# Multi-layer trunk: rotary attention, retention, gated merge, squared-ReLU MLP

A Trainium2 kernel in raw Bass, and a series of changes to it. Each change is traced through the code, then its result is given.

The kernel runs `DEPTH` layers over a transposed activation `x` of `KT` 128-row tiles, with each engine's whole program written in its own block. The sync engine streams weight units into `raw`; the scalar and vector engines split each unit into `w_hi` and `w_lo`, and the tensor engine multiplies the split operands as three matmuls into PSUM banks such as `pj`, `sc`, `pt`, `yo` and `rb`. The scalar and vector engines evacuate the banks, apply norms, rotary factors, gates and activations, and hand tiles back; GpSimd multiplies evacuated tiles by the rotary cosines. Nothing orders the engines except counting semaphores: `landed`, `hi_done` and `lo_done` for weights, `mm_done` and `bank_free` for banks, and one semaphore for each intermediate. Several counts start with a credit, such as `MM_CREDIT`, and their waits add the same constant.

## The inputs

The reference program's inputs, by name, type and shape:

~~~text
x: float32 [1, 512, 1024]
mix_norm: float32 [2, 1024]
w_in: float32 [2, 1024, 9728]
w_a: float32 [2, 512, 1024]
w_b: float32 [2, 1024, 1024]
w_o: float32 [2, 1024, 1024]
ffn_norm: float32 [2, 1024]
w_up: float32 [2, 1024, 4096]
w_down: float32 [2, 4096, 1024]
final_norm: float32 [1024]
~~~

## The kernel

This version passes the check below. Parts that the changes do not touch are left out, as marked.

~~~python
from contextlib import ExitStack
import concourse.bass as bass
from concourse import mybir
P = 128
F32 = mybir.dt.float32
F32R = mybir.dt.float32r
BF16 = mybir.dt.bfloat16
ALU = mybir.AluOpType
ACT = mybir.ActivationFunctionType
EPS = 1e-6
HALVES = (slice(0, 1024), slice(1024, 2048))
SHUFFLE = [(i + 8 if i < 8 else i - 8) if i < 16 else i for i in range(32)]
UNIT_CREDIT = 4
MM_CREDIT = 4
BANK_CREDIT = 1
WARM = 14
def trunk(nc, a):
    S = a["x"].shape[1]
    D = a["x"].shape[2]
    DEPTH = a["w_in"].shape[0]
    KT = D // P
    TB = S // P
    FF = a["w_up"].shape[2]
    GROUPS, PAIRS = 3, 4
    DH = 64
    A_W = GROUPS * PAIRS * P
    HEADS = 2 * PAIRS
    RH, RV = 4, 256
    AW = PAIRS * P
    KA = AW // P
    CH = FF // D
    COL_QR = 3 * A_W
    COL_VR = COL_QR + 2 * RH * P
    COL_GR = COL_VR + RH * RV
    COL_GA = COL_GR + RH * RV
    COL_GB = COL_GA + D
    V_U, P_U, G_U, O_U, M_U = 2, 6, 4, 2, 8
# ... lines 38 to 42 left out
    LU = M0 + CH * M_U
    LQ = LU - P0
    with ExitStack() as ctx:
        def sb(name, shape, dt):
            return ctx.enter_context(nc.sbuf_tensor(name, shape, dt))
        def ps(name, cols):
            return ctx.enter_context(nc.psum_tensor(name, [P, cols], F32))
        def sem(name):
            return ctx.enter_context(nc.semaphore(name))
# ... lines 52 to 83 left out
        def at(scope, name, shape, dt):
            off = top.get(scope, zone0)
            n = 2 if dt == BF16 else 4
            for d in shape[1:]:
                n *= d
            top[scope] = off + -(-n // 32) * 32
            return nc.alloc_sbuf_tensor_at(name, shape, dt, offset=off)
# ... lines 91 to 121 left out
        z_hi = at("G", "z_hi", [P, KT, S], F32R)
        z_lo = at("G", "z_lo", [P, KT, S], F32R)
        pad = top["G"]
        y_hi = at("G", "y_hi", [P, KA, S], F32R)
        y_lo = at("G", "y_lo", [P, KA, S], F32R)
        sB = at("G", "sB", [P, 2, S], F32)
        top["G"] += 9216
        sA = at("G", "sA", [P, 2, S], F32)
        u_hi, u_lo = z_hi, z_lo
        top["N"] = pad
        ssum = at("N", "ssum", [P, S], F32)
        sq = at("N", "sq", [P, 2, S], F32)
        diag = at("N", "diag", [P, TB, P], F32)
        hn = at("N", "hn", [P, 2, S], F32)
        relu = at("N", "relu", [P, 2, S], F32)
        relu2 = at("N", "relu2", [P, 2, S], F32)
        x_nat = at("X", "x_nat", [P, TB, D], F32)
        stage = at("Y", "stage", [P, TB, D], F32)
        for k_, v_ in top.items():
            assert v_ <= nc.sbuf_usable_end, (k_, v_, nc.sbuf_usable_end)
        pj = [ps(f"pj{i}", S) for i in range(2)]
        sc = ps("sc", 2 * S)
        pt = ps("pt", 2 * S)
        yo = ps("yo", S)
        rb = ps("rb", S)
        sigR = [qkR[:, 0, :], prob[:, 0, :]]
        sqR = [qkR[:, 1, :], prob[:, 1, :]]
        root = prob[:, 1, :]
        xbank = [sc[:, 0:S], sc[:, S:2 * S], pt[:, 0:S], pt[:, S:2 * S]]
        tbank = [yo[:], rb[:], pj[0][:], pj[1][:]]
        fbank = [xbank[0:2], xbank[2:4], [yo[:], pj[0][:]], [pj[1][:], rb[:]]]
        vbanks = [xbank, [yo[:], pj[0][:], pj[1][:], rb[:]], xbank]
        gains_in = sem("gains_in")
        mask_in = sem("mask_in")
        ident_in = sem("ident_in")
        tables_in = sem("tables_in")
        tables_done = sem("tables_done")
        const_set = sem("const_set")
        X_PIECES = ((0, 1), (1, 2), (2, 4), (4, 6), (6, 8))
        x_in = [sem(f"x_in{i}") for i in range(len(X_PIECES))]
# ... lines 162 to 181 left out
        spread_done = sem("spread_done")
        rstd_all_done = sem("rstd_all_done")
        rstd_sent = sem("rstd_sent")
        rstd_res = sem("rstd_res")
        total_done = sem("total_done")
        mean_sq = sem("mean_sq")
        hn_done = sem("hn_done")
        h_hi_done = sem("h_hi_done")
        h_ready = sem("h_ready")
        v_done = sem("v_done")
        v_out = sem("v_out")
        rot_swap = sem("rot_swap")
        rot_sin = sem("rot_sin")
        rot_cos = sem("rot_cos")
        rot_out = sem("rot_out")
        att_qk = sem("att_qk")
        att_masked = sem("att_masked")
        att_exp = sem("att_exp")
        att_turned = sem("att_turned")
# ... lines 201 to 239 left out
        relu_scaled = sem("relu_scaled")
        split_hi = sem("split_hi")
        split_done = sem("split_done")
        merged = sem("merged")
        m_hi_done = sem("m_hi_done")
        m_ready = sem("m_ready")
        relu2_done = sem("relu2_done")
        u_hi_done = sem("u_hi_done")
        u_ready = sem("u_ready")
        f_turned = sem("f_turned")
        f_staged = [sem(f"f_staged{i}") for i in range(2)]
        out_done = sem("out_done")
        st0 = [sum(S - P * i for i in range(j)) for j in range(TB)]
        ST_ORDER = (0, 1, 2, 3)
        ST_BANK = (0, 0, 0, S - P)
        def score_bank(j):
            return (sc, pt)[j % 2]
        def keys(side, j):
            return slice(2 * P, 4 * P) if side else slice(0 if j >= 1 else P, 2 * P)
        def by_residue(v):
            return v.rearrange("p (m r) -> p r m", r=4)
        block = ctx.enter_context(nc.Block())
# ... lines 262 to 270 left out
        rstd_scratch = nc.dram_tensor("rstd_scratch", [S, 1], F32, kind="Internal").ap()
        scratch = nc.dram_tensor("stats_scratch", [S, 2 * 2], F32, kind="Internal").ap()
        x_scratch = nc.dram_tensor("x_scratch", [P, KT, S], F32, kind="Internal").ap()
        row_scratch = nc.dram_tensor("row_scratch", [2 * 2, S], F32, kind="Internal").ap()
        @block.sync
        def _(sp):
            def x_piece(i):
                c = slice(X_PIECES[i][0] * P, X_PIECES[i][1] * P)
                sp.dma_start(x_nat[:, :, c], a["x"].rearrange("b (t p) d -> p (b t) d", p=P)[:, :, c]).then_inc(x_in[i], 16)
            x_piece(0)
            def load(n, halves, opens=None):
                for i, (dst, src) in enumerate(halves):
                    sp.wait_ge(lo_done, (n - 1) * 2 + i + 1 + UNIT_CREDIT)
                    if opens and i == 0:
                        sp.sem_inc(opens, 1)
                    sp.dma_start(dst, src).then_inc(landed[i], 16)
            def pair(v, *ts):
                d = raw[:].rearrange("p (o k c) -> p o k c", o=2, c=P)
                return [(d[:, o], v[:, :, t, :]) for o, t in enumerate(ts)]
            def cols(v, t):
                d = raw[:].rearrange("p (k c) -> p k c", k=KT)
                return [(d[:, m:m + 4, :], v[:, m:m + 4, t, :]) for m in (0, 4)]
            def half_unit(n, v, t):
                d = raw[:].rearrange("p (k c) -> p k c", k=KT)
                sp.wait_ge(lo_done, (n - 1) * 2 + 1 + UNIT_CREDIT)
                sp.dma_start(d[:, 0:KA, :], v[:, 0:KA, t, :]).then_inc(landed[0], 16)
                sp.wait_ge(lo_done, (n - 1) * 2 + 2 + UNIT_CREDIT)
                sp.sem_inc(landed[1], 16)
            for l in range(0, DEPTH):
# ... lines 300 to 318 left out
                def residues_of_rstd():
                    sp.wait_ge(rstd_done, l + 1)
                    sp.dma_start(rstd_scratch.rearrange("(b p) c -> p b c", p=P), rstd[:, 0:TB].unsqueeze(2),
                                 allow_slow_non_contiguous=True).then_inc(rstd_sent, 16)
                    sp.wait_ge(rstd_sent, l * 16 + 16)
                    sp.dma_start(rstd[:, TB:2 * TB], rstd_scratch.rearrange("(p r) c -> p (r c)", r=TB)).then_inc(rstd_res, 16)
                def x_out():
                    sp.wait_ge(h_ready, (2 * l + 1) * KT)
                    sp.dma_start(x_scratch, x[:]).then_inc(x_spilled, 16)
                def x_again():
                    sp.wait_ge(y_done, (l + 1) * PAIRS + 1)
                    sp.wait_ge(x_spilled, l * 16 + 16)
                    sp.dma_start(x[:], x_scratch).then_inc(x_back, 16)
# ... lines 332 to 338 left out
                def first_four(n, v, i):
                    loads = [(n + g, v[l], PAIRS * g + i, PAIRS * (GROUPS + g) + i) for g in range(GROUPS)]
                    return loads + [(n + 3, v[l], COL_QR // P + i, COL_QR // P + RH + i)]
                def load_pair(n, v, t0, t1, opens=None):
                    load(n, pair(v, t0, t1), opens)
# ... lines 344 to 366 left out
                for i in range(0, PAIRS - 1):
                    J = l * PAIRS + i
# ... lines 369 to 402 left out
            for b in range(TB):
                for i in range(2):
                    c = slice(i * S, (i + 1) * S)
                    sp.wait_ge(f_staged[i], b + 1)
                    sp.dma_start(out_v[b][:, c], stage[:, b, c]).then_inc(out_done, 16)
            sp.wait_ge(out_done, 16 * 2 * TB)
        @block.scalar
        def _(act):
# ... lines 411 to 414 left out
            def hi_halves(n, s):
                for i, c in enumerate(HALVES):
                    act.wait_ge(landed[i], n * 16 + 16)
                    nc.scalar.copy(w_hi[s][:, c], raw[:, c]).then_inc(hi_done, 1)
            def ahead(l, base, per, i, u):
                n = l * LU + base + i * per + u + 1
                if n == 1 or n == DEPTH * LU:
                    return
                act.wait_ge(mm_done, n * 2 - 2 + MM_CREDIT)
                hi_halves(n, (u + 1) % 2)
            def banks(l, base, per, i, u):
                return l * LQ + base - P0 + i * per + u
            def square(J, k):
                if k >= 2:
                    act.wait_ge(sum_done, J * (KT - 1) + max(k - 2, 1))
                nc.scalar.activation(sq[:, k % 2, :], x[:, k, :], ACT.Square).then_inc(sq_done, 1)
            def split(J, k):
                act.wait_ge(hn_done, J * KT + k + 1)
                nc.scalar.copy(h_hi[:, k, :], hn[:, k % 2, :]).then_inc(h_hi_done, 1)
            def rms(i):
                act.wait_ge(mean_done, i + 1)
                nc.scalar.activation(std[:], rb[:, 0:TB], ACT.Sqrt, bias=eps[:]).then_inc(std_done, 1)
            def x_copy(k):
                act.wait_ge(x_turned, k + 1)
                nc.scalar.copy(x[:, k, :], tbank[k % 4]).then_inc(x_init, 1)
            def x_square(k):
                act.wait_ge(x_init, k + 1)
                square(0, k)
            def hi_half(n, i):
                act.wait_ge(landed[i], n * 16 + 16)
                nc.scalar.copy(w_hi[n % 2][:, HALVES[i]], raw[:, HALVES[i]]).then_inc(hi_done, 1)
            x_copy(0)
            act.wait_ge(first_in[0], 16)
            nc.scalar.copy(w_hi[0][:, 0:512], raw[:, 0:512]).then_inc(first_hi, 1)
            split(0, 0)
            x_copy(1)
            act.wait_ge(first_in[1], 16)
            nc.scalar.copy(w_hi[0][:, 512:1024], raw[:, 512:1024]).then_inc(hi_done, 1)
            split(0, 1)
            x_square(0)
# ... lines 455 to 461 left out
                    x_copy(k + 1)
                if k == 3:
                    hi_half(1, 0)
                if k == 5:
                    hi_half(1, 1)
            x_square(KT - 1)
            for l in range(0, DEPTH):
                ahead(l, V0, V_U, 0, 0)
                ahead(l, V0, V_U, 0, 1)
                rms(l)
                for g in range(0, GROUPS - 1):
                    if g > 0:
                        ahead(l, V0, V_U, g, 1)
                    ahead(l, V0, V_U, g, 2)
                ahead(l, V0, V_U, GROUPS - 1, 1)
                def rot_in(i, u, o):
                    t = 2 * u + o
                    act.wait_ge(mm_done, (l * LU + P0 + i * P_U + u) * 2 + o + 1 + MM_CREDIT)
                    act.wait_ge(rot_out, (l * PAIRS + i) * 8 + t + 1)
                    if u < GROUPS:
                        nc.scalar.copy(rot[:], pj[o][:]).then_inc(bank_free[o], 1)
                    else:
                        nc.scalar.copy(rot[:], pj[o][:])
                        nc.scalar.copy(swp[0:64, :], pj[o][64:128, :])
                        nc.scalar.copy(swp[64:128, :], pj[o][0:64, :]).then_inc(bank_free[o], 1)
                def exp(J, j):
                    for hh in range(2):
                        for side in range(2):
                            act.wait_ge(att_masked, (J * 4 + j) * 4 + 2 * hh + side + 1)
                            c, at_ = keys(side, j), side * TB + j
                            nc.scalar.activation(probs[j % 2][:, hh, c], probs[j % 2][:, hh, c], ACT.Exp, scale=-1.0,
                                                 bias=stats[:, at_, 0, hh:hh + 1],
                                                 accum_out=stats[:, at_, 1, hh:hh + 1]).then_inc(att_exp, 1)
                def probT_out(J, j):
                    act.wait_ge(att_turned, J * 4 + j + 1)
# ... lines 497 to 503 left out
                def share_power(J):
                    act.wait_ge(share_diff, J * 3 + 3)
                    nc.scalar.activation(shares[:, 0:16], shares[:, 0:16], ACT.Exp).then_inc(share_exp, 1)
                def rows_copy(J):
                    act.wait_ge(rows_turned, J + 1)
                    nc.scalar.copy(rows, yo[0:2 * 2 * TB, 0:P]).then_inc(rows_out, 1)
                def vR_out(i, o):
                    act.wait_ge(mm_done, (l * LU + P0 + i * P_U + 4) * 2 + o + 1 + MM_CREDIT)
# ... lines 512 to 519 left out
                def key_high(J, o):
                    act.wait_ge(rot_out, J * 8 + 6 + o + 1 + 1)
                    act.wait_ge(x_spilled, l * 16 + 16)
                    nc.scalar.copy(qkR_hi[:, o, :], qkR[:, o, :]).then_inc(key_hi, 1)
                def st_high(J, j):
                    act.wait_ge(st_out, J * TB + ST_ORDER.index(j) + 1 + 1)
                    w = S - j * P
                    nc.scalar.copy(ST_hi[:, st0[j]:st0[j] + w], swp[:, 0:w]).then_inc(st_hi, 1)
                def ret_square(J, e):
                    act.wait_ge(ret_out, J * 2 + e + 1)
                    nc.scalar.activation(sqR[e], rb[:], ACT.Square).then_inc(ret_sq, 1)
                def gate_sig(i, o):
                    act.wait_ge(bank_free[o], banks(l, P0, P_U, i, 6) + BANK_CREDIT)
                    nc.scalar.activation(sigR[o], silu[:, o, :], ACT.Sigmoid).then_inc(g_sigmoid, 1)
                def ret_hi(J):
                    act.wait_ge(ret_sum, J + 1)
                    nc.scalar.copy(square_hi[:], sqR[0]).then_inc(ret_sum_hi, 1)
                def ret_root(J):
                    act.wait_ge(ret_mean, J + 1)
                    nc.scalar.activation(root, rb[:], ACT.Sqrt, bias=eps[:], scale=1.0 / RV).then_inc(ret_std, 1)
                def attend(i):
                    J = l * PAIRS + i
# ... lines 542 to 566 left out
                for i in range(0, PAIRS - 1):
                    J = l * PAIRS + i
# ... lines 569 to 593 left out
                def split_z(ks):
                    for k in ks:
                        nc.scalar.copy(z_hi[:, k, :], z[:, k, :]).then_inc(split_hi, 1)
                def gate(p, u, o):
                    act.wait_ge(bank_free[o], l * LQ + G0 - P0 + p * G_U + u + 1 + BANK_CREDIT)
                    dst = (sA, sB)[u]
                    nc.scalar.activation(dst[:, o, :], dst[:, o, :], ACT.Sigmoid).then_inc(gate_sigmoid, 1)
                def y_split(j):
                    act.wait_ge(y_done, l * PAIRS + j + 1 + 1)
                    nc.scalar.copy(y_hi[:, j, :], y[:, j, :]).then_inc(y_hi_done, 1)
# ... lines 604 to 625 left out
                def added(u, o, count):
                    act.wait_ge(bank_free[o], count + BANK_CREDIT)
# ... lines 628 to 633 left out
                def relu_out(c, u, o):
                    act.wait_ge(mm_done, (l * LU + M0 + c * M_U + u) * 2 + o + 1 + MM_CREDIT)
                    nc.scalar.activation(relu[:, o, :], pj[o][:], ACT.Relu).then_inc(bank_free[o], 1)
                def u_split(c, u, o):
                    t = 2 * u + o if u < 8 else 8 + o
                    act.wait_ge(relu2_done, (l * CH + c) * 8 + t + 1)
                    nc.scalar.copy(u_hi[:, t % 8, :], relu2[:, o, :]).then_inc(u_hi_done, 1)
                def up(c, u):
                    ahead(l, M0, M_U, c, u)
                    for o in range(2):
                        relu_out(c, u, o)
                        u_split(c, u, o)
# ... lines 646 to 649 left out
                u_split(0, 0, 1)
                for c in range(0, CH - 1):
                    for u in (1, 2, 3):
                        up(c, u)
                    for u in (4, 5, 6, 7):
                        ahead(l, M0, M_U, c, u)
                    up(c, 8)
                for u in (1, 2, 3):
                    up(CH - 1, u)
                for u in (4, 5, 6, 7):
                    ahead(l, M0, M_U, CH - 1, u)
                    for o in range(2):
                        added(u, o, l * LQ + M0 - P0 + (CH - 1) * M_U + u + 1)
                        square(2 * l + 2, 2 * (u - 4) + o)
                        if l < DEPTH - 1:
                            split(2 * l + 2, 2 * (u - 4) + o)
            rms(DEPTH)
            act.wait_ge(rstd_done, DEPTH + 1)
            for b in range(TB):
                act.wait_ge(f_turned, b + 1)
                nc.scalar.activation(stage[:, b, 0:S], fbank[b][0], ACT.Copy,
                                     scale=rstd[:, b:b + 1]).then_inc(f_staged[0], 1)
        @block.gpsimd
        def _(pool):
            nc.gpsimd.memset(ones[:], 1.0).then_inc(const_set, 1)
            nc.gpsimd.memset(inv_d[:], 1.0 / D).then_inc(const_set, 1)
            nc.gpsimd.memset(eps[:], EPS).then_inc(const_set, 1)
            nc.gpsimd.memset(shares[:], 0.0).then_inc(const_set, 1)
            for l in range(0, DEPTH):
                for i in range(0, PAIRS):
                    J = l * PAIRS + i
                    q = l * LQ + i * P_U
                    for u in range(4):
                        for o in range(2):
                            pool.wait_ge(bank_free[o], q + u + 1 + BANK_CREDIT)
                            pool.wait_ge(rot_out, J * 8 + 2 * u + o + 1)
                            pool.wait_ge(tables_done, l + 1)
                            nc.gpsimd.tensor_tensor(rcos[:], rot[:], cosA if u < 3 else cosR,
                                                    ALU.mult).then_inc(rot_cos, 1)
        @block.vector
        def _(dve):
# ... lines 691 to 700 left out
            def lo_half(n, s, i):
                c = HALVES[i]
                dve.wait_ge(hi_done, n * 2 + i + 1)
                nc.vector.tensor_tensor(w_lo[s][:, c], raw[:, c], w_hi[s][:, c], ALU.subtract).then_inc(lo_done, 1)
            def lo(n, s):
                for i in range(2):
                    lo_half(n, s, i)
            def scale(J, k, g):
                if k >= 2:
                    dve.wait_ge(h_ready, J * KT + k - 1)
                nc.vector.tensor_scalar(hn[:, k % 2, :], x[:, k, :], g[:, k:k + 1], None,
                                        ALU.mult).then_inc(hn_done, 1)
            def add_square(J, k):
                dve.wait_ge(sq_done, J * KT + k + 1)
                if k > 1:
                    dve.wait_ge(sum_done, J * (KT - 1) + k - 1)
                nc.vector.tensor_tensor(ssum[:], sq[:, 0, :] if k == 1 else ssum[:], sq[:, k % 2, :],
                                        ALU.add).then_inc(sum_done, 1)
            def split(J, k):
                dve.wait_ge(h_hi_done, J * KT + k + 1)
                nc.vector.tensor_tensor(h_lo[:, k, :], hn[:, k % 2, :], h_hi[:, k, :],
                                        ALU.subtract).then_inc(h_ready, 1)
            def scale_and_split(J, k, g):
                scale(J, k, g)
                if k >= 1:
                    add_square(J, k)
                split(J, k)
            def scale_in_place(J, k, g):
                dve.wait_ge(sq_done, J * KT + k + 1)
                nc.vector.tensor_scalar(x[:, k, :], x[:, k, :], g[:, k:k + 1], None, ALU.mult).then_inc(hn_done, 1)
            def rms(i):
                dve.wait_ge(std_done, i + 1)
                nc.vector.reciprocal(rstd[:, 0:TB], std[:]).then_inc(rstd_done, 1)
                dve.wait_ge(rstd_done, i + 1)
            def rms_diag(l):
                for b in range(TB):
                    mm = nc.vector.tensor_scalar(diag[:, b, :], ident[:], rstd[:, b:b + 1], None, ALU.mult)
                mm.then_inc(diag_done, 1)
            def rms_spread(l):
                dve.wait_ge(spread_done, l + 1)
                nc.vector.tensor_copy(rstd_all[:], rb[:]).then_inc(rstd_all_done, 1)
                dve.wait_ge(rstd_all_done, 2 * l + 1)
            def rms_squared(l):
                dve.wait_ge(total_done, l + 1)
                nc.vector.tensor_scalar(rstd_all[:], rb[:], 1.0 / D, EPS, ALU.mult, ALU.add).then_inc(mean_sq, 1)
                dve.wait_ge(mean_sq, l + 1)
                nc.vector.reciprocal(rstd_all[:], rstd_all[:]).then_inc(rstd_all_done, 1)
                dve.wait_ge(rstd_all_done, 2 * l + 2)
            def x_scale(k):
                dve.wait_ge(x_init, k + 1)
                scale(0, k, gains[:, 0, :])
# ... lines 752 to 757 left out
            x_scale(1)
            dve.wait_ge(hi_done, 1)
            nc.vector.tensor_tensor(w_lo[0][:, 512:1024], raw[:, 512:1024], w_hi[0][:, 512:1024],
                                    ALU.subtract).then_inc(lo_done, 1)
            split(0, 1)
            x_scale(2)
            lo_half(0, 0, 1)
            for k in range(2, KT):
                split(0, k)
                if k >= 3:
                    add_square(0, k - 2)
                if k + 1 < KT:
                    x_scale(k + 1)
                if k == 3:
                    lo_half(1, 1, 0)
                if k == 5:
                    lo_half(1, 1, 1)
            add_square(0, KT - 2)
            add_square(0, KT - 1)
            dve.wait_ge(ident_in, 16)
            dve.wait_ge(mask_in, 16)
            for l in range(0, DEPTH):
                nc.vector.tensor_scalar(gain[:].rearrange("p w k -> p (w k)"),
                                        gains[:, l * 2 + 1:l * 2 + 3, :].rearrange("p w k -> p (w k)"), 1.0, None,
                                        ALU.mult).then_inc(gain_set, 1)
                if l > 0:
                    lo(l * LU + V0 + 1, 1)
                lo(l * LU + V0 + 2, 0)
                rms(l)
                rms_diag(l)
                for g in range(GROUPS):
                    if g > 0:
                        lo(l * LU + V0 + g * V_U + 2, 0)
                    for b in range(TB):
# ... lines 792 to 798 left out
                        nc.vector.tensor_scalar(vA[:, b, g * AW:(g + 1) * AW], vbanks[g][b],
                                                rstd[:, at_:at_ + 1], None, ALU.mult).then_inc(v_out, 1)
                    if g < GROUPS - 1:
                        lo(l * LU + V0 + g * V_U + 3, 1)
# ... lines 803 to 807 left out
                def rotary(i, u, o):
                    t = 2 * u + o
                    J = l * PAIRS + i
# ... lines 811 to 817 left out
                    nc.vector.tensor_tensor(swp[:], swp[:], sinA if u < GROUPS else sinR,
                                            ALU.mult).then_inc(rot_sin, 1)
                    dve.wait_ge(rot_sin, J * 8 + t + 1)
                    dve.wait_ge(rot_cos, J * 8 + t + 1)
                    if u == 0:
                        nc.vector.tensor_tensor(qk[:, t, :], rcos[:], swp[:], ALU.add).then_inc(rot_out, 1)
                    elif u < GROUPS:
                        nc.vector.tensor_tensor(qk[:, t, :].rearrange("p (r m) -> p r m", r=4),
                                                by_residue(rcos[:]), by_residue(swp[:]),
                                                ALU.add).then_inc(rot_out, 1)
                    else:
                        nc.vector.tensor_tensor(qkR[:, o, :], rcos[:], swp[:], ALU.add).then_inc(rot_out, 1)
# ... lines 830 to 873 left out
                def y_of(i):
                    return y[:, i, :]
                def y_sum(i):
                    J = l * PAIRS + i
# ... lines 878 to 891 left out
                def key_low(J, o):
                    dve.wait_ge(key_hi, J * 2 + o + 1)
                    nc.vector.tensor_tensor(qkR_lo[:, o, :], qkR[:, o, :], qkR_hi[:, o, :],
                                            ALU.subtract).then_inc(key_lo, 1)
# ... lines 896 to 901 left out
                def vR_low(i, o):
                    J = l * PAIRS + i
# ... lines 904 to 911 left out
                def z_of(i, e):
                    return z[:, 2 * i + e, :]
                def ret_copy(i, e):
                    dve.wait_ge(ret_mm, (l * PAIRS + i) * 2 + e + 1 + 2)
                    nc.vector.tensor_scalar(z_of(i, e), rb[:], 1.0, None, ALU.mult).then_inc(ret_out, 1)
                def gate_scale(i, o):
                    dve.wait_ge(mm_done, (l * LU + P0 + i * P_U + 5) * 2 + o + 1 + MM_CREDIT)
                    nc.vector.tensor_tensor(silu[:, o, :], pj[o][:], rstd_all[:], ALU.mult).then_inc(bank_free[o], 1)
                def silu_gate(J, o):
                    dve.wait_ge(g_sigmoid, J * 2 + o + 1)
                    nc.vector.tensor_tensor(silu[:, o, :], silu[:, o, :], sigR[o], ALU.mult).then_inc(silu_done, 1)
                def ret_add(J):
                    dve.wait_ge(ret_sq, J * 2 + 2)
                    nc.vector.tensor_tensor(sqR[0], sqR[1], sqR[0], ALU.add).then_inc(ret_sum, 1)
                def ret_lo(J):
                    dve.wait_ge(ret_sum_hi, J + 1)
                    nc.vector.tensor_tensor(square_lo[:], sqR[0], square_hi[:], ALU.subtract).then_inc(ret_sum_lo, 1)
                def ret_inverse(J):
                    dve.wait_ge(ret_std, J + 1 + 1)
                    nc.vector.reciprocal(root, root).then_inc(ret_rstd, 1)
                def ret_scale(i, e):
                    J = l * PAIRS + i
# ... lines 934 to 939 left out
                def attend(i):
                    J = l * PAIRS + i
# ... lines 942 to 979 left out
                for i in range(0, PAIRS - 1):
                    J = l * PAIRS + i
# ... lines 982 to 996 left out
                def split_z(ks):
                    for k in ks:
                        dve.wait_ge(split_hi, l * KT + k + 1)
                        nc.vector.tensor_tensor(z_lo[:, k, :], z[:, k, :], z_hi[:, k, :],
                                                ALU.subtract).then_inc(split_done, 1)
                def y_split(j):
                    dve.wait_ge(y_hi_done, l * PAIRS + j + 1)
                    nc.vector.tensor_tensor(y_lo[:, j, :], y[:, j, :], y_hi[:, j, :],
                                            ALU.subtract).then_inc(y_ready, 1)
                def gate(p, u, o):
                    dve.wait_ge(mm_done, (l * LU + G0 + p * G_U + u) * 2 + o + 1 + MM_CREDIT)
                    dve.wait_ge(m_ready, (l * 4 + p) * 2 + o + 1)
                    nc.vector.tensor_tensor((sA, sB)[u][:, o, :], pj[o][:], rstd_all[:],
                                            ALU.mult).then_inc(bank_free[o], 1)
                def merge(p):
                    J = l * 4 + p
# ... lines 1013 to 1050 left out
                dve.wait_ge(mm_done, (g0 + 2) * 2 + 1 + MM_CREDIT)
                nc.vector.tensor_tensor(sB[:, 0, :], pj[0][:], sB[:, 0, :], ALU.mult).then_inc(bank_free[0], 1)
                for j in range(1, PAIRS):
                    y_split(j)
# ... lines 1055 to 1062 left out
                def x_add(n, t, o):
                    dve.wait_ge(mm_done, n * 2 + o + 1 + MM_CREDIT)
                    nc.vector.tensor_tensor(x[:, t, :], pj[o][:], x[:, t, :], ALU.add).then_inc(bank_free[o], 1)
                dve.wait_ge(gain_set, l + 1)
                dve.wait_ge(x_back, l * 16 + 16)
# ... lines 1068 to 1073 left out
                def relu_square(c, u, o):
                    t = 2 * u + o if u < 8 else 8 + o
                    dve.wait_ge(bank_free[o], l * LQ + M0 - P0 + c * M_U + u + 1 + BANK_CREDIT)
                    nc.vector.tensor_tensor(relu2[:, o, :], relu[:, o, :], rstd_all[:], ALU.mult).then_inc(relu_scaled, 1)
                    dve.wait_ge(relu_scaled, (l * CH + c) * 8 + t + 1)
                    nc.vector.tensor_tensor(relu2[:, o, :], relu2[:, o, :], relu[:, o, :],
                                            ALU.mult).then_inc(relu2_done, 1)
                    dve.wait_ge(u_hi_done, (l * CH + c) * 8 + t + 1)
                    nc.vector.tensor_tensor(u_lo[:, t % 8, :], relu2[:, o, :], u_hi[:, t % 8, :],
                                            ALU.subtract).then_inc(u_ready, 1)
# ... lines 1084 to 1090 left out
                        for o in range(2):
                            if 4 <= u < 8:
                                x_add(l * LU + M0 + c * M_U + u, 2 * (u - 4) + o, o)
                            else:
                                relu_square(c, u, o)
                for u in (1, 2, 3):
                    lo(l * LU + M0 + (CH - 1) * M_U + u + 1, (u + 1) % 2)
                    for o in range(2):
                        relu_square(CH - 1, u, o)
                for u in (4, 5, 6, 7):
                    if u < 7 or l < DEPTH - 1:
                        lo(l * LU + M0 + (CH - 1) * M_U + u + 1, (u + 1) % 2)
                    for o in range(2):
                        t = 2 * (u - 4) + o
                        x_add(l * LU + M0 + (CH - 1) * M_U + u, t, o)
                        dve.wait_ge(bank_free[o], l * LQ + M0 - P0 + (CH - 1) * M_U + u + 1 + BANK_CREDIT)
                        if l < DEPTH - 1:
                            scale_and_split(2 * l + 2, t, gain[:, 1, :])
                        else:
                            if t >= 1:
                                add_square(2 * l + 2, t)
                            scale_in_place(2 * l + 2, t, gain[:, 1, :])
            rms(DEPTH)
            for b in range(TB):
                dve.wait_ge(f_turned, b + 1)
                nc.vector.tensor_scalar(stage[:, b, S:D], fbank[b][1], rstd[:, b:b + 1], None,
                                        ALU.mult).then_inc(f_staged[1], 1)
        @block.tensor
        def _(pe):
            pe.sem_inc(mm_done, MM_CREDIT)
            pe.sem_inc(ret_mm, 2)
            pe.wait_ge(const_set, 1)
            def warm_up(n):
                for _ in range(n):
                    nc.tensor.matmul(rb[:, 0:P], ones[:], ones[:], start=True, stop=True)
            warm_up(WARM // 2)
            pe.wait_ge(ident_in, 16)
# ... lines 1128 to 1141 left out
            def mean(J):
                pe.wait_ge(sum_done, (J + 1) * (KT - 1))
                for b in range(TB):
                    mm = nc.tensor.matmul(rb[:, b:b + 1], ssum[:, b * P:(b + 1) * P], inv_d[:], start=True, stop=True)
                mm.then_inc(mean_done, 1)
            def total(l):
                pe.wait_ge(sum_done, (2 * l + 2) * (KT - 1))
                nc.tensor.matmul(rb[:], ones[:], ssum[:], start=True, stop=True).then_inc(total_done, 1)
            def spread(l):
                pe.wait_ge(diag_done, l + 1)
                for b in range(TB):
                    mm = nc.tensor.matmul(rb[:, b * P:(b + 1) * P], ones[:], diag[:, b, :], start=True, stop=True)
                mm.then_inc(spread_done, 1)
            def weights(n, half=1):
                pe.wait_ge(lo_done, n * 2 + half + 1 + UNIT_CREDIT)
            def three(out, s, wc, acts, first, last):
                nc.tensor.matmul(out, w_hi[s][:, wc], acts[0], start=first, stop=False)
                nc.tensor.matmul(out, w_hi[s][:, wc], acts[1], start=False, stop=False)
                return nc.tensor.matmul(out, w_lo[s][:, wc], acts[0], start=False, stop=last)
            def tile_half(s, o, acts, ks, kt=KT, ready=None, by_tile=False):
                for k in ks:
                    if ready:
                        ready(k)
                    at_ = o * 1024 + k * P if by_tile else k * 256 + o * P
                    mm = three(pj[o][:], s, slice(at_, at_ + P),
                               (acts[0][:, k, :], acts[1][:, k, :]), k == 0, k == kt - 1)
                if ks[-1] == kt - 1:
                    mm.then_inc(mm_done, 1)
            def unit(n, q, s, acts, kt=KT, ready=None, behind=(None, None)):
                def first(k):
                    if k % (KT // 2) == 0:
                        weights(n, k // (KT // 2))
                    if ready:
                        ready(k)
# ... lines 1176 to 1183 left out
            for l in range(DEPTH):
                def values_half(g, u):
                    for kk in range(4):
                        k = 4 * u + kk
                        n = l * LU + V0 + g * V_U + u
                        if n == 0 and kk == 0:
                            pe.wait_ge(first_lo, 1)
                        elif n == 0 and kk == 1:
                            weights(n, 0)
                        elif kk % 2 == 0:
                            weights(n, kk // 2)
                        if g == 0:
                            pe.wait_ge(h_ready, l * 2 * KT + k + 1)
                        w = slice(kk * 512, kk * 512 + 512)
                        for b in range(TB):
                            if k == 0 and g == 2:
                                pe.wait_ge(v_out, (l * GROUPS + 1) * TB + b + 1)
                            if k == 0 and g == 1:
                                if b == TB - 1:
                                    pe.wait_ge(std_done, l + 1)
                                elif l == 0:
                                    pe.wait_ge(x_init, KT)
                                elif b >= 1:
                                    pe.wait_ge(bank_free[b - 1], l * LQ + BANK_CREDIT)
                            out = vbanks[g][b]
                            if g == 0:
                                hh, hl = h_hi[:, k, b * P:(b + 1) * P], h_lo[:, k, b * P:(b + 1) * P]
                            else:
                                hh, hl = by_residue(h_hi[:, k, :])[:, b], by_residue(h_lo[:, k, :])[:, b]
                            nc.tensor.matmul(out, hh, w_hi[u][:, w], start=(k == 0), stop=False)
                            nc.tensor.matmul(out, hh, w_lo[u][:, w], start=False, stop=False)
                            mm = nc.tensor.matmul(out, hl, w_hi[u][:, w], start=False, stop=(k == KT - 1))
                            if k == KT - 1 and b < TB - 1:
                                mm.then_inc(v_done, 1)
                        if n == 0:
                            for t in ((2, 3), (4, 5), (6, 7), ())[kk]:
                                x_turn(t)
                    mm.then_inc(mm_done, 2)
# ... lines 1222 to 1228 left out
                spread(l)
                def queries_keys(i, behind=(None, None)):
                    for u in range(GROUPS):
                        for o in range(2):
# ... lines 1233 to 1260 left out
                def values(i, jj):
                    J = l * PAIRS + i
# ... lines 1263 to 1278 left out
                    mm.then_inc(att_pv, 1)
                def st(i, j):
                    J = l * PAIRS + i
                    if j == 0:
                        pe.wait_ge(key_lo, J * 2 + 2)
                        pe.wait_ge(ret_std, J + 1)
                        pe.wait_ge(rstd_all_done, 2 * l + 1)
                    elif j != 3:
                        pe.wait_ge(st_out, J * TB + ST_ORDER.index(j) + 1)
                    q0 = min(j * P, S - 2 * P)
                    at_ = S - 2 * P if j == TB - 1 else 0
                    out, k, q = rb[:, at_:at_ + S - q0], slice(j * P, (j + 1) * P), slice(q0, S)
                    nc.tensor.matmul(out, qkR_hi[:, 1, k], qkR_hi[:, 0, q], start=True, stop=False)
                    nc.tensor.matmul(out, qkR_hi[:, 1, k], qkR_lo[:, 0, q], start=False, stop=False)
                    nc.tensor.matmul(out, qkR_lo[:, 1, k], qkR_hi[:, 0, q], start=False, stop=True).then_inc(st_mm, 1)
                def ret(i, e):
                    J = l * PAIRS + i
                    if e == 0:
                        pe.wait_ge(st_lo, (J + 1) * (TB - 1))
                        for o in range(2):
# ... lines 1299 to 1311 left out
                def ret_ones(J):
                    pe.wait_ge(ret_sum_lo, J + 1)
                    pe.wait_ge(ret_out, J * 2 + 2)
                    nc.tensor.matmul(rb[:], ones[:].bitcast(F32R), square_hi[:], start=True, stop=False)
                    nc.tensor.matmul(rb[:], ones[:].bitcast(F32R), square_lo[:], start=False, stop=True).then_inc(ret_mean, 1)
                def share_rows(J):
                    pe.wait_ge(share_done, J + 1)
                    nc.tensor.matmul(yo[:, 0:P], shares[:], ident[:], start=True, stop=True).then_inc(rows_turned, 1)
                def attend(i):
                    J = l * PAIRS + i
# ... lines 1322 to 1363 left out
                def pair_end(i):
                    ret(i, 1)
                    values(i, 0)
                    values(i, 1)
                def pair_mean(J):
                    ret_ones(J)
                    share_rows(J)
                queries_keys(0)
                for i in range(PAIRS - 1):
                    J = l * PAIRS + i
# ... lines 1374 to 1424 left out
    def tables(half, base):
        inv = (f(1.0) / (f(base) ** (np.arange(half, dtype=f) / f(half)))).astype(f)
        ang = (pos[None, :] * inv[:, None]).astype(f)
        return np.cos(ang).astype(f), np.sin(ang).astype(f)
# ... lines 1429 to 1447 left out
_INS = ["x", "w_in", "w_a", "w_b", "w_o", "w_up", "w_down"]
def kernel(**inputs):
# ... lines 1450 to 1460 left out
    for name, v in arrays.items():
        feeds[f"in_{name}"] = v
        aps[name] = nc.dram_tensor(f"in_{name}", v.shape, mybir.dt.from_np(v.dtype), kind="ExternalInput").ap()
    aps["out"] = nc.dram_tensor("out_x", shape, F32, kind="ExternalOutput").ap()
# ... lines 1465 to 1468 left out
~~~

## The check

Each version is built for the chip and then run in the instruction-level simulator with its race detector on. The run must end, and the outputs must be finite and agree with the reference within bounds. A version can fail by a data race (a PSUM bank conflict among them), a semaphore race, a deadlock, NaN or inf, wrong values, a read of memory that it has not written, or a refusal by the build. The simulator fills memory that was never written with NaN and refuses most reads of bytes that still belong to an earlier tile.

## Change 1, to the kernel above

~~~diff
--- before.py
+++ after.py
@@ -128,6 +128,9 @@
         top["G"] += 9216
         sA = at("G", "sA", [P, 2, S], F32)
         u_hi, u_lo = z_hi, z_lo
+        top["res_lo"], top["res_hi"] = zone0, zone0 + 3 * KT * S * 4
+        res_hi = at("res_hi", "res_hi", [P, KT, S], F32R)
+        res_lo = at("res_lo", "res_lo", [P, KT, S], F32R)
         top["N"] = pad
         ssum = at("N", "ssum", [P, S], F32)
         sq = at("N", "sq", [P, 2, S], F32)
@@ -188,6 +191,7 @@
         hn_done = sem("hn_done")
         h_hi_done = sem("h_hi_done")
         h_ready = sem("h_ready")
+        res_done = sem("res_done")
         v_done = sem("v_done")
         v_out = sem("v_out")
         rot_swap = sem("rot_swap")
@@ -431,6 +435,11 @@
             def split(J, k):
                 act.wait_ge(hn_done, J * KT + k + 1)
                 nc.scalar.copy(h_hi[:, k, :], hn[:, k % 2, :]).then_inc(h_hi_done, 1)
+            def by_residues(l, k):
+                act.wait_ge(h_ready, l * 2 * KT + k + 1)
+                nc.scalar.copy(res_hi[:, k, :].rearrange("p (r m) -> p r m", r=4), by_residue(h_hi[:, k, :]))
+                nc.scalar.copy(res_lo[:, k, :].rearrange("p (r m) -> p r m", r=4),
+                               by_residue(h_lo[:, k, :])).then_inc(res_done, 1)
             def rms(i):
                 act.wait_ge(mean_done, i + 1)
                 nc.scalar.activation(std[:], rb[:, 0:TB], ACT.Sqrt, bias=eps[:]).then_inc(std_done, 1)
@@ -473,6 +482,9 @@
                     if g > 0:
                         ahead(l, V0, V_U, g, 1)
                     ahead(l, V0, V_U, g, 2)
+                    if g == 0:
+                        for k in range(4, KT):
+                            by_residues(l, k)
                 ahead(l, V0, V_U, GROUPS - 1, 1)
                 def rot_in(i, u, o):
                     t = 2 * u + o
@@ -1194,6 +1206,8 @@
                             weights(n, kk // 2)
                         if g == 0:
                             pe.wait_ge(h_ready, l * 2 * KT + k + 1)
+                        elif g == 1:
+                            pe.wait_ge(res_done, l * KT + k + 1)
                         w = slice(kk * 512, kk * 512 + 512)
                         for b in range(TB):
                             if k == 0 and g == 2:
@@ -1209,7 +1223,7 @@
                             if g == 0:
                                 hh, hl = h_hi[:, k, b * P:(b + 1) * P], h_lo[:, k, b * P:(b + 1) * P]
                             else:
-                                hh, hl = by_residue(h_hi[:, k, :])[:, b], by_residue(h_lo[:, k, :])[:, b]
+                                hh, hl = res_hi[:, k, b * P:(b + 1) * P], res_lo[:, k, b * P:(b + 1) * P]
                             nc.tensor.matmul(out, hh, w_hi[u][:, w], start=(k == 0), stop=False)
                             nc.tensor.matmul(out, hh, w_lo[u][:, w], start=False, stop=False)
                             mm = nc.tensor.matmul(out, hl, w_hi[u][:, w], start=False, stop=(k == KT - 1))
@@ -1285,8 +1299,8 @@
                         pe.wait_ge(rstd_all_done, 2 * l + 1)
                     elif j != 3:
                         pe.wait_ge(st_out, J * TB + ST_ORDER.index(j) + 1)
-                    q0 = min(j * P, S - 2 * P)
-                    at_ = S - 2 * P if j == TB - 1 else 0
+                    q0 = j * P
+                    at_ = ST_BANK[j]
                     out, k, q = rb[:, at_:at_ + S - q0], slice(j * P, (j + 1) * P), slice(q0, S)
                     nc.tensor.matmul(out, qkR_hi[:, 1, k], qkR_hi[:, 0, q], start=True, stop=False)
                     nc.tensor.matmul(out, qkR_hi[:, 1, k], qkR_lo[:, 0, q], start=False, stop=False)
~~~

The scalar engine now copies `h_hi` and `h_lo` slices from 4 upward into residue order in `res_hi` and `res_lo`, which later value groups read, and `st` narrows its last score tile. Two things are to be checked: whether `st` leaves each tile in `rb` where its readers expect it, and whether `res_done` reaches every count `values_half` awaits, with each slice read already written.

For the last tile `q0 = j * P` is 384 and `ST_BANK[3]` is `S - P`, also 384, so query q lands in column q of `rb`. The removed lines put it at 256 + (q - 256), which is the same column. Tiles 0 to 2 keep `q0` at 0, 128 and 256 and start at column 0. `st_decayed` takes `w = S - j * P` queries, 128 for tile 3, so this place holds.

`res_hi` is created by this diff, and only `by_residues` writes it, called under `for k in range(4, KT)`. In layer 0 the call for slice 4 raises `res_done` from 0 to 1. `values_half` at group 1, k 0 waits for `l * KT + k + 1`, which is 1, so slice 4's increment lets it through. Its first matmul takes `res_hi[:, k, b * P:(b + 1) * P]` with k 0, and slice 0 has had no write.

A second fault stands behind this one: four increments in layer 0 cannot reach the 5 awaited at k 4. The tensor engine issues k 0 before k 4, so the read of unwritten memory is met first.

Verdict: it reads memory that it has not written, or goes out of bounds.

Result: the version read memory that it had not written, or went out of bounds.

~~~text
RuntimeError: Attempt to read data for sbuf tensor res_hi_78 (id: 61) accessed memory that's uninitialized
~~~

## Change 2, to the kernel above

~~~diff
--- before.py
+++ after.py
@@ -128,6 +128,9 @@
         top["G"] += 9216
         sA = at("G", "sA", [P, 2, S], F32)
         u_hi, u_lo = z_hi, z_lo
+        top["res_lo"], top["res_hi"] = zone0, zone0 + 3 * KT * S * 4
+        res_hi = at("res_hi", "res_hi", [P, KT, S], F32R)
+        res_lo = at("res_lo", "res_lo", [P, KT, S], F32R)
         top["N"] = pad
         ssum = at("N", "ssum", [P, S], F32)
         sq = at("N", "sq", [P, 2, S], F32)
@@ -188,6 +191,7 @@
         hn_done = sem("hn_done")
         h_hi_done = sem("h_hi_done")
         h_ready = sem("h_ready")
+        res_done = sem("res_done")
         v_done = sem("v_done")
         v_out = sem("v_out")
         rot_swap = sem("rot_swap")
@@ -431,6 +435,11 @@
             def split(J, k):
                 act.wait_ge(hn_done, J * KT + k + 1)
                 nc.scalar.copy(h_hi[:, k, :], hn[:, k % 2, :]).then_inc(h_hi_done, 1)
+            def by_residues(l, k):
+                act.wait_ge(h_ready, l * 2 * KT + k + 1)
+                nc.scalar.copy(res_hi[:, k, :].rearrange("p (r m) -> p r m", r=4), by_residue(h_hi[:, k, :]))
+                nc.scalar.copy(res_lo[:, k, :].rearrange("p (r m) -> p r m", r=4),
+                               by_residue(h_lo[:, k, :])).then_inc(res_done, 1)
             def rms(i):
                 act.wait_ge(mean_done, i + 1)
                 nc.scalar.activation(std[:], rb[:, 0:TB], ACT.Sqrt, bias=eps[:]).then_inc(std_done, 1)
@@ -468,7 +477,10 @@
             for l in range(0, DEPTH):
                 ahead(l, V0, V_U, 0, 0)
                 ahead(l, V0, V_U, 0, 1)
+                by_residues(l, 0)
                 rms(l)
+                for k in range(1, 4):
+                    by_residues(l, k)
                 for g in range(0, GROUPS - 1):
                     if g > 0:
                         ahead(l, V0, V_U, g, 1)
@@ -1194,6 +1206,8 @@
                             weights(n, kk // 2)
                         if g == 0:
                             pe.wait_ge(h_ready, l * 2 * KT + k + 1)
+                        elif g == 1:
+                            pe.wait_ge(res_done, l * KT + k + 1)
                         w = slice(kk * 512, kk * 512 + 512)
                         for b in range(TB):
                             if k == 0 and g == 2:
@@ -1209,7 +1223,7 @@
                             if g == 0:
                                 hh, hl = h_hi[:, k, b * P:(b + 1) * P], h_lo[:, k, b * P:(b + 1) * P]
                             else:
-                                hh, hl = by_residue(h_hi[:, k, :])[:, b], by_residue(h_lo[:, k, :])[:, b]
+                                hh, hl = res_hi[:, k, b * P:(b + 1) * P], res_lo[:, k, b * P:(b + 1) * P]
                             nc.tensor.matmul(out, hh, w_hi[u][:, w], start=(k == 0), stop=False)
                             nc.tensor.matmul(out, hh, w_lo[u][:, w], start=False, stop=False)
                             mm = nc.tensor.matmul(out, hl, w_hi[u][:, w], start=False, stop=(k == KT - 1))
@@ -1285,8 +1299,8 @@
                         pe.wait_ge(rstd_all_done, 2 * l + 1)
                     elif j != 3:
                         pe.wait_ge(st_out, J * TB + ST_ORDER.index(j) + 1)
-                    q0 = min(j * P, S - 2 * P)
-                    at_ = S - 2 * P if j == TB - 1 else 0
+                    q0 = j * P
+                    at_ = ST_BANK[j]
                     out, k, q = rb[:, at_:at_ + S - q0], slice(j * P, (j + 1) * P), slice(q0, S)
                     nc.tensor.matmul(out, qkR_hi[:, 1, k], qkR_hi[:, 0, q], start=True, stop=False)
                     nc.tensor.matmul(out, qkR_hi[:, 1, k], qkR_lo[:, 0, q], start=False, stop=False)
~~~

The scalar engine copies slices 0 to 3 of `h_hi` and `h_lo` into residue order around `rms`, later value groups read `res_hi` and `res_lo`, and `st` narrows its last score tile. Two things are to be checked: whether every slice that `values_half` awaits through `res_done` is produced by a `by_residues` call, and whether `res_hi` and `res_lo` occupy bytes no live tensor holds.

`res_done` is created by this diff, and its only increment is the second copy of `by_residues`. Layer 0 calls that function with k 0 before `rms(l)` and k 1 to 3 after it, so the count ends at 4. `values_half` at group 1 waits for `l * KT + k + 1`. Its first half, k 0 to 3, needs 1 to 4 and runs. Its second half starts at k 4 and needs 5, so the tensor engine stops there.

The scalar engine would give the fifth increment in `by_residues(1, 0)`, behind the rest of layer 0. Before that stands `ahead(l, V0, V_U, g, 2)` with g 1, where n is V0 + 5 and the wait is `n * 2 - 2 + MM_CREDIT`. That asks for unit V0 + 3, which is `values_half(1, 1)`, the stopped one; its `mm.then_inc(mm_done, 2)` comes after k 7. Each engine waits for the other.

`res_lo` takes 16384 bytes from `zone0` and `res_hi` 16384 from `zone0` + 49152, so the two are disjoint. What else holds those bytes cannot alter these counts.

Verdict: it deadlocks.

Result: the version deadlocked.

~~~text
DeadlockException: Deadlock detected!
simulate(): machine quiescent with 40 timeline(s) still parked — deadlock:
  core 0 I-131: parked on SemWait { wait: SyncWait { sync_type: semaphore, id: 124, ant_name: Some("lo_done"), wait_mode: sem_ge_imm, wait_value: Some(15), wait_reg: None }, receive_overhead_ns: 0 }
  core 0 I-3175: parked on SemWait { wait: SyncWait { sync_type: semaphore, id: 126, ant_name: Some("bank_free0"), wait_mode: sem_ge_imm, wait_value: Some(2), wait_reg: None }, receive_overhead_ns: 8 }
  core 0 I-3541: parked on SemWait { wait: SyncWait { sync_type: semaphore, id: 144, ant_name: Some("v_done"), wait_mode: sem_ge_imm, wait_value: Some(4), wait_reg: None }, receive_overhead_ns: 11 }
[cut]
~~~

## Change 3, to the kernel above

This one passes the check and is taken as given; a later change starts from it.

~~~diff
--- before.py
+++ after.py
@@ -128,6 +128,9 @@
         top["G"] += 9216
         sA = at("G", "sA", [P, 2, S], F32)
         u_hi, u_lo = z_hi, z_lo
+        top["res_lo"], top["res_hi"] = zone0, zone0 + 3 * KT * S * 4
+        res_hi = at("res_hi", "res_hi", [P, KT, S], F32R)
+        res_lo = at("res_lo", "res_lo", [P, KT, S], F32R)
         top["N"] = pad
         ssum = at("N", "ssum", [P, S], F32)
         sq = at("N", "sq", [P, 2, S], F32)
@@ -188,6 +191,7 @@
         hn_done = sem("hn_done")
         h_hi_done = sem("h_hi_done")
         h_ready = sem("h_ready")
+        res_done = sem("res_done")
         v_done = sem("v_done")
         v_out = sem("v_out")
         rot_swap = sem("rot_swap")
@@ -431,6 +435,11 @@
             def split(J, k):
                 act.wait_ge(hn_done, J * KT + k + 1)
                 nc.scalar.copy(h_hi[:, k, :], hn[:, k % 2, :]).then_inc(h_hi_done, 1)
+            def by_residues(l, k):
+                act.wait_ge(h_ready, l * 2 * KT + k + 1)
+                nc.scalar.copy(res_hi[:, k, :].rearrange("p (r m) -> p r m", r=4), by_residue(h_hi[:, k, :]))
+                nc.scalar.copy(res_lo[:, k, :].rearrange("p (r m) -> p r m", r=4),
+                               by_residue(h_lo[:, k, :])).then_inc(res_done, 1)
             def rms(i):
                 act.wait_ge(mean_done, i + 1)
                 nc.scalar.activation(std[:], rb[:, 0:TB], ACT.Sqrt, bias=eps[:]).then_inc(std_done, 1)
@@ -468,11 +477,17 @@
             for l in range(0, DEPTH):
                 ahead(l, V0, V_U, 0, 0)
                 ahead(l, V0, V_U, 0, 1)
+                by_residues(l, 0)
                 rms(l)
+                for k in range(1, 4):
+                    by_residues(l, k)
                 for g in range(0, GROUPS - 1):
                     if g > 0:
                         ahead(l, V0, V_U, g, 1)
                     ahead(l, V0, V_U, g, 2)
+                    if g == 0:
+                        for k in range(4, KT):
+                            by_residues(l, k)
                 ahead(l, V0, V_U, GROUPS - 1, 1)
                 def rot_in(i, u, o):
                     t = 2 * u + o
@@ -1194,6 +1209,8 @@
                             weights(n, kk // 2)
                         if g == 0:
                             pe.wait_ge(h_ready, l * 2 * KT + k + 1)
+                        elif g == 1:
+                            pe.wait_ge(res_done, l * KT + k + 1)
                         w = slice(kk * 512, kk * 512 + 512)
                         for b in range(TB):
                             if k == 0 and g == 2:
@@ -1209,7 +1226,7 @@
                             if g == 0:
                                 hh, hl = h_hi[:, k, b * P:(b + 1) * P], h_lo[:, k, b * P:(b + 1) * P]
                             else:
-                                hh, hl = by_residue(h_hi[:, k, :])[:, b], by_residue(h_lo[:, k, :])[:, b]
+                                hh, hl = res_hi[:, k, b * P:(b + 1) * P], res_lo[:, k, b * P:(b + 1) * P]
                             nc.tensor.matmul(out, hh, w_hi[u][:, w], start=(k == 0), stop=False)
                             nc.tensor.matmul(out, hh, w_lo[u][:, w], start=False, stop=False)
                             mm = nc.tensor.matmul(out, hl, w_hi[u][:, w], start=False, stop=(k == KT - 1))
@@ -1285,8 +1302,8 @@
                         pe.wait_ge(rstd_all_done, 2 * l + 1)
                     elif j != 3:
                         pe.wait_ge(st_out, J * TB + ST_ORDER.index(j) + 1)
-                    q0 = min(j * P, S - 2 * P)
-                    at_ = S - 2 * P if j == TB - 1 else 0
+                    q0 = j * P
+                    at_ = ST_BANK[j]
                     out, k, q = rb[:, at_:at_ + S - q0], slice(j * P, (j + 1) * P), slice(q0, S)
                     nc.tensor.matmul(out, qkR_hi[:, 1, k], qkR_hi[:, 0, q], start=True, stop=False)
                     nc.tensor.matmul(out, qkR_hi[:, 1, k], qkR_lo[:, 0, q], start=False, stop=False)
~~~

## Change 4, to the kernel above

~~~diff
--- before.py
+++ after.py
@@ -675,6 +675,12 @@
             nc.gpsimd.memset(inv_d[:], 1.0 / D).then_inc(const_set, 1)
             nc.gpsimd.memset(eps[:], EPS).then_inc(const_set, 1)
             nc.gpsimd.memset(shares[:], 0.0).then_inc(const_set, 1)
+            for k in range(1, KT):
+                pool.wait_ge(sq_done, k + 1)
+                if k > 1:
+                    pool.wait_ge(sum_done, k - 1)
+                nc.gpsimd.tensor_tensor(ssum[:], sq[:, 0, :] if k == 1 else ssum[:], sq[:, k % 2, :],
+                                        ALU.add).then_inc(sum_done, 1)
             for l in range(0, DEPTH):
                 for i in range(0, PAIRS):
                     J = l * PAIRS + i
@@ -764,16 +770,12 @@
             lo_half(0, 0, 1)
             for k in range(2, KT):
                 split(0, k)
-                if k >= 3:
-                    add_square(0, k - 2)
                 if k + 1 < KT:
                     x_scale(k + 1)
                 if k == 3:
                     lo_half(1, 1, 0)
                 if k == 5:
                     lo_half(1, 1, 1)
-            add_square(0, KT - 2)
-            add_square(0, KT - 1)
             dve.wait_ge(ident_in, 16)
             dve.wait_ge(mask_in, 16)
             for l in range(0, DEPTH):
~~~

The first round of square sums into `ssum` moves from the vector engine's `add_square` calls to a loop on GpSimd. Two things are to be checked: whether `sq_done` and `sum_done` order each GpSimd add against the scalar engine's writes of `sq` and the previous add, and whether the vector engine's next writes of `ssum` and increments of `sum_done` are ordered after those adds and `mean`.

`sq` has two slots. GpSimd's add k waits for `sq_done` at k + 1, so squares 0 to k are complete, and for k > 1 for `sum_done` at k - 1, the previous add. The Trainium skill's GPSIMD page says consecutive Pool instructions are no barrier between cores, while a wait on the completion semaphore is one. `square(0, k)` from k 2 waits for `max(k - 2, 1)`, the add that last read slot `k % 2`. Squares 0 and 1 need no add, and add k needs no square beyond k, so the two waits form no circle.

The loop runs k 1 to 7, the same seven adds the vector engine gave up, so `sum_done` reaches 7. `mean(J)` waits for `(J + 1) * (KT - 1)`, at least 7, before it reads `ssum`. Its `mean_done` gates the scalar engine's `rms(0)`, whose `std_done` gates the vector engine's `rms(0)`. Every later `add_square` stands behind that wait, and every later `square` behind the scalar engine's `rms(0)`. The next writes of `ssum` and `sq` and the eighth increment therefore follow all seven adds and the matmuls of `mean`.

Verdict: it passes the check.

Result: the version passed the check.

## Change 5, on top of change 3

~~~diff
--- before.py
+++ after.py
@@ -1302,8 +1302,8 @@
                         pe.wait_ge(rstd_all_done, 2 * l + 1)
                     elif j != 3:
                         pe.wait_ge(st_out, J * TB + ST_ORDER.index(j) + 1)
-                    q0 = j * P
-                    at_ = ST_BANK[j]
+                    q0 = min(j * P, S - 2 * P)
+                    at_ = S - 2 * P if j == TB - 1 else 0
                     out, k, q = rb[:, at_:at_ + S - q0], slice(j * P, (j + 1) * P), slice(q0, S)
                     nc.tensor.matmul(out, qkR_hi[:, 1, k], qkR_hi[:, 0, q], start=True, stop=False)
                     nc.tensor.matmul(out, qkR_hi[:, 1, k], qkR_lo[:, 0, q], start=False, stop=False)
~~~

The score matmuls in `st` return to a minimum width of 2 * P queries, so the last tile starts at column S - 2 * P of `rb`. Two things are to be checked: whether the columns at `ST_BANK` still hold the queries their readers expect, and whether the wider last tile, issued without a `st_out` wait, avoids columns of `rb` whose earlier results are still needed.

With S 512, `q0` is 0, 128, 256 and 256 for tiles 0 to 3, and `at_` is 0, 0, 0 and 256. At the `ST_BANK` columns 0, 0, 0 and 384 stand queries 0, 128, 256 and 256 + (384 - 256) = 384, which is `j * P` for each tile. `st_decayed` takes `w = S - j * P` queries, 128 for tile 3, found in columns 384 to 511. The added columns 256 to 383 lie below that window.

`st_high` treats `st_out` at `J * TB + 3` as tile 1 taken, and `st` waits for that count before tile 2. Tile 1's columns 0 to 383 are then free. Tile 2 fills 0 to 255 and tile 3 fills 256 to 511, with no shared column. Tile 3's `start=True` clears bits over the bank, but the Trainium skill's PSUM page says it clears no data, and tile 2's accumulation group has ended.

Bank conflicts go by bank, not column. The version it starts from also wrote tile 3 into the one bank of `rb` without a `st_out` wait, so the wider write reaches no new bank; the first kernel, which passes, has these same two lines in `st`. Its operand slice, queries 256 to 511, is the one tile 2 already reads.

Verdict: it passes the check.

Result: the version passed the check.
